# Attention phase: the turn of the scanned products into key-major layout, split into two 64-query row halves of the tensor array, with the layouts and semaphores of R, rt and RT that go with it

A Trainium2 kernel in raw Bass, reviewed for correctness before it was run.

## The reference

~~~python
import math
import jax, jax.numpy as jnp
from jax import lax
import numpy as np
D_MODEL = 1024
BATCH = 1
SEQ = 4096
DEPTH = 1
CHUNK = 64
D_MIX = D_MODEL
SB_HEADS = 8
SB_HEAD_DIM = 64
SB_WIDTH = SB_HEADS * SB_HEAD_DIM
LRU_WIDTH = D_MIX - SB_WIDTH
LRU_BLOCKS = 8
LRU_BLOCK_W = LRU_WIDTH // LRU_BLOCKS
CONV_W = 4
RG_C = 8.0
Q_BLOCK = 128
N_GROUPS = 4
EXPERTS_PER_GROUP = 8
N_EXPERTS = N_GROUPS * EXPERTS_PER_GROUP
TOP_K_FINE = 2
D_EXPERT = 512
EPS = 1e-6
IN_COLS = 3 * SB_WIDTH + 2 * LRU_WIDTH
kernel_name = "hymba_stickbreak_rglru_hiermoe"
def _rms(x, g):
    xf = x.astype(jnp.float32)
    y = xf * lax.rsqrt(jnp.mean(xf * xf, axis=-1, keepdims=True) + EPS)
    return (y * g.astype(jnp.float32)).astype(x.dtype)
def _stick_breaking(q, k, v):
    b, h, s, d = q.shape
    nb = s // Q_BLOCK
    scale = 1.0 / math.sqrt(d)
    qb = q.reshape(b, h, nb, Q_BLOCK, d).transpose(2, 0, 1, 3, 4)
    key_pos = jnp.arange(s)
    def one_block(args):
        q_blk, blk = args
        t_pos = blk * Q_BLOCK + jnp.arange(Q_BLOCK)
        mask = key_pos[None, :] < t_pos[:, None]
        z = jnp.einsum('bhqd,bhkd->bhqk', q_blk, k).astype(jnp.float32) * scale
        log_nb_raw = jax.nn.log_sigmoid(-z)
        log_b = z + log_nb_raw
        log_nb = jnp.where(mask, log_nb_raw, 0.0)
        excl = lax.cumsum(log_nb, axis=3, reverse=True) - log_nb
        a = jnp.where(mask, jnp.exp(log_b + excl), 0.0)
        return jnp.einsum('bhqk,bhkd->bhqd', a.astype(v.dtype), v)
    out = lax.map(one_block, (qb, jnp.arange(nb)))
    return out.transpose(1, 0, 3, 2, 4).reshape(b, s, h * d)
def _causal_dwconv(x, w, bias):
    c = x.shape[-1]
    y = lax.conv_general_dilated(
        x, w.reshape(CONV_W, 1, c).astype(x.dtype), window_strides=(1,),
        padding=[(CONV_W - 1, 0)], dimension_numbers=('NWC', 'WIO', 'NWC'),
        feature_group_count=c)
    return y + bias
def _rglru(xc, w_rgate, b_rgate, w_igate, b_igate, lam):
    b, s, c = xc.shape
    xb = xc.reshape(b, s, LRU_BLOCKS, LRU_BLOCK_W)
    r = jax.nn.sigmoid(jnp.einsum('bsnc,ncd->bsnd', xb, w_rgate).reshape(b, s, c) + b_rgate)
    i = jax.nn.sigmoid(jnp.einsum('bsnc,ncd->bsnd', xb, w_igate).reshape(b, s, c) + b_igate)
    log_a = RG_C * r.astype(jnp.float32) * jax.nn.log_sigmoid(lam.astype(jnp.float32))
    a = jnp.exp(log_a)
    mult = jnp.sqrt(-jnp.expm1(2.0 * log_a))
    u = mult * (i * xc).astype(jnp.float32)
    def combine(left, right):
        a1, b1 = left
        a2, b2 = right
        return a1 * a2, a2 * b1 + b2
    _, hseq = lax.associative_scan(combine, (a, u), axis=1)
    return hseq.astype(xc.dtype)
def _hier_moe(u, w_group, b_group, w_fine, b_fine, w_e_gate, w_e_up, w_e_down):
    b, s, d = u.shape
    n = b * s
    xt = u.reshape(n, d)
    g_logits = (xt @ w_group + b_group).astype(jnp.float32)
    g_probs = jax.nn.softmax(g_logits, axis=-1)
    g_idx = jnp.argmax(g_probs, axis=-1)
    g_p = jnp.take_along_axis(g_probs, g_idx[:, None], axis=-1)
    f_logits = (xt @ w_fine + b_fine).astype(jnp.float32).reshape(n, N_GROUPS, EXPERTS_PER_GROUP)
    f_logits = jnp.take_along_axis(f_logits, g_idx[:, None, None], axis=1)[:, 0]
    f_probs = jax.nn.softmax(f_logits, axis=-1)
    top_p, top_i = lax.top_k(f_probs, TOP_K_FINE)
    top_p = top_p / jnp.sum(top_p, axis=-1, keepdims=True)
    weights = (g_p * top_p).reshape(-1)
    expert_ids = (g_idx[:, None] * EXPERTS_PER_GROUP + top_i).reshape(-1).astype(jnp.int32)
    order = jnp.argsort(expert_ids)
    tok = order // TOP_K_FINE
    xs = xt[tok]
    sizes = jnp.bincount(expert_ids, length=N_EXPERTS).astype(jnp.int32)
    hg = lax.ragged_dot(xs, w_e_gate, sizes)
    hu = lax.ragged_dot(xs, w_e_up, sizes)
    ys = lax.ragged_dot(jax.nn.silu(hg) * hu, w_e_down, sizes)
    ys = ys * weights[order][:, None].astype(ys.dtype)
    out = jnp.zeros((n, d), ys.dtype).at[tok].add(ys)
    return out.reshape(b, s, d).astype(u.dtype)
def setup_inputs(seed: int = 0) -> dict:
    key = jax.random.key(seed)
    ks = jax.random.split(key, 24)
    f32 = jnp.float32
    nrm = lambda k, shp, fan: jax.random.normal(k, shp, f32) * (fan ** -0.5)
    u_dec = jax.random.uniform(ks[10], (LRU_WIDTH,), f32, 0.9, 0.999)
    a0 = u_dec ** (1.0 / RG_C)
    lam = jnp.log(a0) - jnp.log1p(-a0)
    return {
        "x": jax.random.normal(ks[0], (BATCH, SEQ, D_MODEL), f32),
        "norm1_g": 1.0 + 0.05 * jax.random.normal(ks[1], (D_MODEL,), f32),
        "w_in": nrm(ks[2], (D_MODEL, IN_COLS), D_MODEL),
        "conv_w": nrm(ks[3], (CONV_W, LRU_WIDTH), CONV_W),
        "conv_b": 0.02 * jax.random.normal(ks[4], (LRU_WIDTH,), f32),
        "w_rgate": nrm(ks[5], (LRU_BLOCKS, LRU_BLOCK_W, LRU_BLOCK_W), LRU_BLOCK_W),
        "b_rgate": 0.02 * jax.random.normal(ks[6], (LRU_WIDTH,), f32),
        "w_igate": nrm(ks[7], (LRU_BLOCKS, LRU_BLOCK_W, LRU_BLOCK_W), LRU_BLOCK_W),
        "b_igate": 0.02 * jax.random.normal(ks[8], (LRU_WIDTH,), f32),
        "lam": lam,
        "sb_norm_g": 1.0 + 0.05 * jax.random.normal(ks[9], (SB_WIDTH,), f32),
        "lru_norm_g": 1.0 + 0.05 * jax.random.normal(ks[11], (LRU_WIDTH,), f32),
        "w_out": nrm(ks[12], (D_MIX, D_MODEL), D_MIX),
        "norm2_g": 1.0 + 0.05 * jax.random.normal(ks[13], (D_MODEL,), f32),
        "w_group": nrm(ks[14], (D_MODEL, N_GROUPS), D_MODEL),
        "b_group": 0.01 * jax.random.normal(ks[15], (N_GROUPS,), f32),
        "w_fine": nrm(ks[16], (D_MODEL, N_EXPERTS), D_MODEL),
        "b_fine": 0.01 * jax.random.normal(ks[17], (N_EXPERTS,), f32),
        "w_e_gate": nrm(ks[18], (N_EXPERTS, D_MODEL, D_EXPERT), D_MODEL),
        "w_e_up": nrm(ks[19], (N_EXPERTS, D_MODEL, D_EXPERT), D_MODEL),
        "w_e_down": nrm(ks[20], (N_EXPERTS, D_EXPERT, D_MODEL), D_EXPERT),
        "final_g": 1.0 + 0.05 * jax.random.normal(ks[21], (D_MODEL,), f32),
    }
def reference(x, norm1_g, w_in, conv_w, conv_b, w_rgate, b_rgate, w_igate, b_igate, lam,
              sb_norm_g, lru_norm_g, w_out, norm2_g, w_group, b_group, w_fine, b_fine,
              w_e_gate, w_e_up, w_e_down, final_g):
    b, s, _ = x.shape
    h = x
    for _layer in range(DEPTH):
        u = _rms(h, norm1_g)
        proj = u @ w_in
        q, k, v, x_lru, g_lru = jnp.split(
            proj, [SB_WIDTH, 2 * SB_WIDTH, 3 * SB_WIDTH, 3 * SB_WIDTH + LRU_WIDTH], axis=-1)
        to_heads = lambda t: t.reshape(b, s, SB_HEADS, SB_HEAD_DIM).transpose(0, 2, 1, 3)
        out_sb = _stick_breaking(to_heads(q), to_heads(k), to_heads(v))
        xc = _causal_dwconv(x_lru, conv_w, conv_b)
        out_lru = _rglru(xc, w_rgate, b_rgate, w_igate, b_igate, lam) * jax.nn.gelu(g_lru, approximate=True)
        mixed = jnp.concatenate([_rms(out_sb, sb_norm_g), _rms(out_lru, lru_norm_g)], axis=-1)
        h = h + mixed @ w_out
        h = h + _hier_moe(_rms(h, norm2_g), w_group, b_group, w_fine, b_fine,
                          w_e_gate, w_e_up, w_e_down)
    return _rms(h, final_g)
_drawn_inputs = setup_inputs
def setup_inputs(seed=0):
    import zlib
    import numpy as np
    out = dict(_drawn_inputs(seed))
    spreads = {}
    factors = {'b_rgate': 6.326, 'b_igate': 5.089, 'b_group': 58.7, 'b_fine': 5.428}
    for name, (base, spread) in spreads.items():
        noise = np.random.default_rng([zlib.crc32(name.encode()), seed]).standard_normal(out[name].shape)
        drawn = base * np.exp(spread * noise) if base else spread * noise
        out[name] = __import__('jax').numpy.asarray(drawn.astype(out[name].dtype))
    for name, factor in factors.items():
        out[name] = (out[name] * factor).astype(out[name].dtype)
    return out
~~~

## The kernel before

This version passed the check below.

Parts that the change does not touch are left out, as marked.

~~~python
from contextlib import ExitStack
import numpy as np
import concourse.bass as bass
from concourse import mybir
F32 = mybir.dt.float32
F32R = mybir.dt.float32r
BF16 = mybir.dt.bfloat16
I32 = mybir.dt.int32
U32 = mybir.dt.uint32
ALU = mybir.AluOpType
ACT = mybir.ActivationFunctionType
AX = mybir.AxisListType
P = 128
D = 1024
S = 4096
DC = D // P
GT = 512
NG = S // GT
TT = GT // P
NT = S // P
HD = 64
W_SB = 512
W_LRU = 512
NP = W_SB // P
NL = W_LRU // P
CONV = 4
RG_C = 8.0
EPS = 1e-6
NGRP = 4
EPG = 8
NE = NGRP * EPG
DE = 512
FC = DE // P
TOPK = 2
MAX_TILES = S * TOPK // P + NE
WIDE = MAX_TILES + 2
MATRICES = 3
WM = D * DE // P
LEAD = 2
PIECES = 4
MASKED = -1e30
def alloc(nc, ctx):
    held = []
    def sem(name):
        held.append(nc.alloc_semaphore(name))
# ... lines 46 to 51 left out
    sb = lambda name, shape, dt=F32: ctx.enter_context(nc.sbuf_tensor(name, shape, dt))
    ps = lambda name, shape, dt=F32: ctx.enter_context(nc.psum_tensor(name, shape, dt))
    return sb, ps, sem
def hold(engine, k, semaphore, value):
    engine.wait_ge(semaphore, value)
    engine.sem_inc(k.passed, 1)
def f32(ap):
    return ap.bitcast(F32)
def constants(nc, k, io):
    with ExitStack() as ctx:
# ... lines 62 to 95 left out
        def _(dve):
            dve.wait_ge(selected, 1)
            nc.vector.tensor_copy(k.ident_r[:], k.ident[:]).then_inc(filled, 1)
            dve.wait_ge(filled, 2)
class NormedGroups:
# ... lines 101 to 123 left out
    def norm(self, act, G):
        nc = self.nc
        for t in range(TT):
            act.wait_ge(self.x_loaded[t], G * 16 + 16)
            if t > 0:
                act.wait_ge(self.squared, G * TT + t)
            nc.scalar.activation(self.junk[:], self.x[:, t, :], ACT.Square,
                                 accum_out=self.sumsq[:, t:t + 1]).then_inc(self.squared, 1)
        act.wait_ge(self.squared, G * TT + TT)
        nc.scalar.activation(self.rms[:], self.sumsq[:], ACT.Sqrt, scale=1.0 / D,
                             bias=self.k.eps[:]).then_inc(self.rms_ready, 1)
    def scale(self, dve, G):
        nc = self.nc
        if not self.normed:
            dve.wait_ge(self.rms_ready, G + 1)
            nc.vector.reciprocal(self.k.rinv[:, bass.ds(G * TT, TT)], self.rms[:]).then_inc(self.rinv_ready, 1)
            dve.wait_ge(self.rinv_ready, G + 1)
        for t in range(TT):
# ... lines 142 to 145 left out
    def transpose(self, pe, G, c):
        nc = self.nc
        if c == 0:
            pe.wait_ge(self.x_scaled, G * TT + TT)
        pe.wait_ge(self.lo_ready, G * DC + c + 1)
        for t in range(TT):
# ... lines 152 to 219 left out
def qkv(nc, k, io):
    with ExitStack() as outer:
        sb, ps, sem = alloc(nc, outer)
        weights = SplitWeights(nc, io.w_in[:, 0:3 * W_SB], 3 * W_SB, sb, sem, "qkv_")
        with ExitStack() as ctx:
# ... lines 225 to 249 left out
            def _(pool):
# ... lines 251 to 255 left out
                pool.wait_ge(k.spare_filled, 16 * (MAX_TILES - S * TOPK // P))
            @block.tensor
            def _(pe):
                with pe.Fori(0, NG) as G:
# ... lines 260 to 267 left out
                    for j in range(NP):
                        pe.wait_ge(dv_ready, G * NP + j + 1)
                        pe.wait_ge(dv_staged, G * NP + j + 1)
                        for b in range(TT):
                            last = nc.tensor.transpose(dv_tr[j % 2][:, b * P:(b + 1) * P],
                                                       dv[:, j, b * P:(b + 1) * P], k.ident[:])
                        last.then_inc(dv_transposed, 1)
                    for j in range(NP):
                        pe.wait_ge(qk_low, G * 8 + j + 5)
                        ug.product(pe, G, out[j], weights, W_SB + j * P, range(DC)).then_inc(qk_done, 1)
            def split_high(act, G, m):
                act.wait_ge(qk_done, G * 8 + m + 1)
                act.wait_ge(qk_stored[m % 4], G * 64 + (m // 4) * 32 + 32)
                nc.scalar.activation(st_hi[m % 4][:], out[m % 4][:], ACT.Copy).then_inc(qk_high, 1)
            def act_group(act, G, last):
                for j in range(NP):
                    act.wait_ge(v_done, G * NP + j + 1)
                    act.wait_ge(v_carried, G * NP + j + 1)
                    nc.scalar.activation(v[:, j, 1:GT + 1], out[j][:], ACT.Copy).then_inc(v_copied, 1)
                    if j == 1 and not last:
                        ug.norm(act, G + 1)
                for m in range(4):
                    split_high(act, G, m)
                for j in range(NP):
                    act.wait_ge(dv_transposed, G * NP + j + NP + 1)
                    act.wait_ge(dv_stored[j % 2], G * 32 + (j // 2) * 16 + 16)
                    nc.scalar.activation(st_dv[j % 2][:], dv_tr[j % 2][:], ACT.Copy).then_inc(dv_staged, 1)
                for m in range(4, 8):
                    split_high(act, G, m)
# ... lines 297 to 309 left out
            def dve_group(dve, G, last):
                for j in range(NP):
                    dve.wait_ge(v_copied, G * NP + j + 1)
                    dve.wait_ge(dv_transposed, G * NP + j + 1)
                    nc.vector.tensor_tensor(dv[:, j, :], v[:, j, 0:GT], v[:, j, 1:GT + 1],
                                            ALU.subtract).then_inc(dv_ready, 1)
                    nc.vector.tensor_copy(k.v_last[:, bass.ds(G * TT + j * NT, TT)], v[:, j, P::P])
                    dve.wait_ge(dv_ready, G * NP + j + 1)
                    nc.vector.tensor_copy(v[:, j, 0:1], v[:, j, GT:GT + 1]).then_inc(v_carried, 1)
                    if j == 1 and not last:
                        ug.scale(dve, G + 1)
                for m in range(8):
# ... lines 322 to 338 left out
            def store_qk(sp, G, m):
                dst_hi, dst_lo = (io.q_hi, io.q_lo) if m < 4 else (io.k_hi, io.k_lo)
                hold(sp, k, qk_low, G * 8 + m + 5)
                rows = slice((m % 4) * P, (m % 4 + 1) * P)
                sp.dma_start(dst_hi[rows, bass.ds(G * GT, GT)], f32(st_hi[m % 4][:])).then_inc(qk_stored[m % 4], 16)
                sp.dma_start(dst_lo[rows, bass.ds(G * GT, GT)], f32(st_lo[m % 4][:])).then_inc(qk_stored[m % 4], 16)
            def sp_group(sp, G, last):
# ... lines 346 to 349 left out
                for j in range(NP):
                    hold(sp, k, dv_staged, G * NP + j + 3)
                    dst = io.dv[bass.ds(G * GT, GT), j * P:(j + 1) * P].rearrange("(b p) c -> p b c", p=P)
                    sp.dma_start(dst, st_dv[j % 2][:].rearrange("p (b c) -> p b c", b=TT)).then_inc(dv_stored[j % 2], 16)
                for m in range(4, 8):
                    store_qk(sp, G, m)
# ... lines 356 to 370 left out
def lru(nc, k, io):
    with ExitStack() as outer:
# ... lines 373 to 377 left out
        with ExitStack() as ctx:
# ... lines 379 to 385 left out
            H = CONV - 1
# ... lines 387 to 422 left out
            def sp_stores(sp, G):
                for j in range(NL):
                    hold(sp, k, out_ready, G * NL + j + NL + 1)
                    sp.dma_start(io.mix_t[W_SB + j * P:W_SB + (j + 1) * P, bass.ds(G * GT, GT)],
                                 sq[:, j, :]).then_inc(stored[j], 16)
            @block.sync
            def _(sp):
# ... lines 430 to 433 left out
                for n, src in enumerate((io.w_rgate, io.w_igate)):
                    for half in range(2):
                        lanes = slice(64 * half, 64 * half + 64)
                        sp.dma_start(gates[lanes, n, :, 64 * half:64 * half + 64],
                                     src.rearrange("(j half) c d -> half c j d", half=2)[half]).then_inc(gates_loaded, 16)
                weights.load(sp)
# ... lines 440 to 445 left out
                for s in stored:
                    sp.wait_ge(s, 16 * (NG + 1))
            @block.tensor
            def _(pe):
                pe.wait_ge(gates_loaded, 64)
                with pe.Fori(0, NG) as G:
# ... lines 452 to 459 left out
                    for j in range(NL):
                        pe.wait_ge(xc_ready, G * NL + j + 1)
                        for n, free in enumerate((r_ready, i_ready)):
                            pe.wait_ge(free, G * NL + j + 1)
                            nc.tensor.matmul(gate_out[n][:], gates[:, n, j, :], xc[:, 1, j, :],
                                             start=True, stop=True).then_inc(gate_done, 1)
            def act_middle(act, G):
                for j in range(NL):
                    act.wait_ge(x_done, G * NL + j + 1)
                    act.wait_ge(x_carried, G * NL + j + 1)
                    nc.scalar.activation(xl[:, j, H:], out[j][:], ACT.Copy).then_inc(x_copied, 1)
                for j in range(NL):
                    act.wait_ge(g_done, G * NL + j + 1)
# ... lines 473 to 575 left out
                dve.sem_inc(ug.lo_ready, 2)
                dve.sem_inc(g_ready, NL)
                dve.sem_inc(out_ready, NL)
                dve.sem_inc(r_ready, 1)
                dve.sem_inc(i_ready, 1)
                dve.sem_inc(th_ready, NL)
                dve.sem_inc(h_ready, NL)
                dve.sem_inc(in_ready, NL)
                dve.sem_inc(ix_ready, NL)
                ug.scale(dve, 0)
                first_low(dve, weights, ug)
                dve_middle(dve, 0, False)
                with dve.Fori(1, NG - 1) as G:
                    ug.low(dve, G)
                    dve_tail(dve, G - 1)
                    dve_middle(dve, G, False)
                ug.low(dve, NG - 1)
                dve_tail(dve, NG - 2)
                dve_middle(dve, NG - 1, True)
                dve_tail(dve, NG - 1)
            @block.gpsimd
            def _(pool):
                nc.gpsimd.memset(gates[:], 0.0).then_inc(cleared, 1)
                with pool.Fori(0, NG) as G:
                    for j in range(NL):
                        pool.wait_ge(a_ready, G * NL + j + 1)
                        pool.wait_ge(stored[j], G * 16 + 16)
                        nc.gpsimd.tensor_tensor(sq[:, j, :], a[:, j, :], a[:, j, :], ALU.mult).then_inc(sq_ready, 1)
                    for j in range(NL):
                        pool.wait_ge(m_ready, G * NL + j + 1)
                        pool.wait_ge(ix_ready, G * NL + j + NL + 1)
                        nc.gpsimd.tensor_tensor(sq[:, j, :], th[:, j, :], ig[:, j, :], ALU.mult).then_inc(in_ready, 1)
def attention(nc, k, io):
    units = [(G, c) for G in range(NG - 1, -1, -1) for c in range(G, -1, -1)]
    U = len(units)
    K = 4 * U
    SCORE_LEAD, TURN_LEAD = 8, 2
    scale = HD ** -0.5
    with ExitStack() as ctx:
        sb, ps, sem = alloc(nc, ctx)
        q_hi, q_lo = sb("att_q_hi", [P, S], F32R), sb("att_q_lo", [P, S], F32R)
        k_hi, k_lo = sb("att_k_hi", [P, S], F32R), sb("att_k_lo", [P, S], F32R)
        dv = sb("att_dv", [P, NT, P])
        stay = sb("att_stay", [P, 4, 2 * GT])
        R = sb("att_R", [P, 3, 2, TT, GT])
        RT = sb("att_RT", [P, 2, 4, GT])
        stage = sb("att_stage", [P, 2, GT])
        z = [ps(f"att_z{i}", [P, 2 * GT]) for i in range(2)]
        rt = [ps(f"att_rt{i}", [P, GT]) for i in range(2)]
        out = [ps(f"att_out{i}", [P, GT]) for i in range(2)]
        chunk_loaded = [sem(f"att_chunk_loaded{g}") for g in range(NG)]
        z_done = sem("att_z_done")
        stay_ready = sem("att_stay_ready")
        scanned = sem("att_scanned")
        rt_done = [sem(f"att_rt_done{h}") for h in range(2)]
        rt_copied = [sem(f"att_rt_copied{h}") for h in range(2)]
        av_done = sem("att_av_done")
        out_copied = sem("att_out_copied")
        stored = [sem(f"att_stored{i}") for i in range(2)]
        LOADS = 5
        block = ctx.enter_context(nc.Block())
        def unit_of(step):
            G, c = units[step % K // 4]
            return G, c, step % 4
        def bank_of(G):
            return (NG - 1 - G) % 2
        def load_pair(sp, hp, g, pairs):
            cols = slice(g * GT, (g + 1) * GT)
            for dst, src in pairs:
                sp.dma_start(f32(dst[:, cols]), src[bass.ds(hp * P, P), cols]).then_inc(chunk_loaded[g], 16)
        def load_queries(sp, hp, g):
            load_pair(sp, hp, g, ((q_hi, io.q_hi), (q_lo, io.q_lo)))
        def load_keys(sp, hp, g):
            load_pair(sp, hp, g, ((k_hi, io.k_hi), (k_lo, io.k_lo)))
            cols = slice(g * GT, (g + 1) * GT)
            sp.dma_start(dv[:, g * TT:(g + 1) * TT, :],
                         io.dv[cols, bass.ds(hp * P, P)].rearrange("(t p) c -> p t c", p=P)).then_inc(chunk_loaded[g], 16)
        @block.sync
        def _(sp):
            for g in range(NG - 1, -1, -1):
                load_keys(sp, 0, g)
                load_queries(sp, 0, g)
            with sp.Fori(1, NP) as hp:
                for g in range(NG - 1, -1, -1):
                    hold(sp, k, av_done, 4 + (hp - 1) * K + 4 * (units.index((g, g)) + 1))
                    load_keys(sp, hp, g)
                    if g > 0:
                        hold(sp, k, av_done, 4 + (hp - 1) * K + 4 * (units.index((g, 0)) + 1))
                    load_queries(sp, hp, g)
        def keys_of(c, G, qt):
            return (qt + 1) * P if c == G else GT
        def query_start(c, G, s):
            return s * P if c == G else 0
        def scores(pe, hp, step):
            G, c, s = unit_of(step)
            if s == 0 and (c == G or G == NG - 1):
                pe.wait_ge(chunk_loaded[c], (hp + step // K) * 16 * LOADS + 16 * LOADS)
            for t in (step, step + 1):
                qt = t % 4
                width = keys_of(c, G, qt)
                keys, rows = slice(c * GT, c * GT + width), slice(G * GT + qt * P, G * GT + (qt + 1) * P)
                pe.wait_ge(stay_ready, hp * K + t + 1)
                for n, (a, b) in enumerate(((q_hi, k_hi), (q_lo, k_hi), (q_hi, k_lo))):
                    for h in range(2):
                        lanes = slice(h * HD, (h + 1) * HD)
                        last = nc.tensor.matmul(z[t % 2][:, h * GT:h * GT + width], a[lanes, rows], b[lanes, keys],
                                                start=(n == 0), stop=(n == 2 and c != G))
                        if n == 2 and c != G:
                            last.then_inc(z_done, 1)
            if c == G:
                for t in (step, step + 1):
                    width = keys_of(c, G, t % 4)
                    for h in range(2):
                        nc.tensor.matmul(z[t % 2][:, h * GT + width - P:h * GT + width], k.ident_bf[:], k.mask[:],
                                         start=False, stop=True).then_inc(z_done, 1)
        def transposes(pe, hp, step):
            G, c, s = unit_of(step)
            n = step // 4
            for h in range(2):
                pe.wait_ge(scanned, 8 + hp * 8 * U + 8 * n + 7 + h)
                pe.wait_ge(rt_copied[h], hp * K + step + 1)
                for qt in range(query_start(c, G, s) // P, TT):
                    last = nc.tensor.transpose(rt[h][:, qt * P:(qt + 1) * P], R[:, n % 3, h, qt, s * P:(s + 1) * P],
                                               k.ident[:])
                last.then_inc(rt_done[h], 1)
        def values(pe, hp, step):
            G, c, s = unit_of(step)
            if c == G and s == 0:
                pe.wait_ge(out_copied, hp * NG + (NG - 1 - G) + 1)
            for h in range(2):
                pe.wait_ge(rt_copied[h], hp * K + step + 2)
            queries = slice(query_start(c, G, s), GT)
            for h in range(2):
                last = nc.tensor.matmul(out[bank_of(G)][h * HD:(h + 1) * HD, queries], dv[:, c * TT + s, h * HD:(h + 1) * HD],
                                        RT[:, h, s, queries], start=(c == G and s == 0), stop=(c == 0 and s == 3))
            last.then_inc(av_done, 1)
        def pe_pair(pe, hp, i, end):
            if 0 <= 2 * i + TURN_LEAD < end:
                transposes(pe, hp, 2 * i + TURN_LEAD)
            if 2 * i + SCORE_LEAD < end:
                scores(pe, hp, 2 * i + SCORE_LEAD)
            if 0 <= 2 * i + TURN_LEAD < end:
                transposes(pe, hp, 2 * i + TURN_LEAD + 1)
            if i >= 0:
                for step in (2 * i, 2 * i + 1):
                    values(pe, hp, step)
        def over_heads(engine, pair):
            for i in range(-SCORE_LEAD // 2, 0):
                pair(engine, 0, i, K)
            with engine.Fori(0, NP - 1) as hp:
                for i in range(K // 2):
                    pair(engine, hp, i, 2 * K)
            for i in range(K // 2):
                pair(engine, NP - 1, i, K)
        @block.tensor
        def _(pe):
            over_heads(pe, pe_pair)
        def sigmoids(act, hp, step):
            G, c, s = unit_of(step)
            act.wait_ge(z_done, hp * 2 * K + 2 * step + 2)
            act.wait_ge(scanned, hp * 2 * K + 2 * step + 2)
            width = keys_of(c, G, s)
            pair = lambda tile: tile.rearrange("p (h n) -> p h n", h=2)[:, :, 0:width]
            done = nc.scalar.activation(pair(stay[:, step % 4, :]), pair(z[step % 2][:]), ACT.Sigmoid, scale=-scale)
            done.then_inc(stay_ready, 1)
        def turned(act, hp, step):
            G, c, s = unit_of(step)
            queries = slice(query_start(c, G, s), GT)
            for h in range(2):
                act.wait_ge(rt_done[h], 12 + hp * K + step + 1)
                if h == 0:
                    act.wait_ge(av_done, hp * K + step + 1)
                nc.scalar.activation(RT[:, h, s, queries], rt[h][:, queries], ACT.Copy).then_inc(rt_copied[h], 1)
        def results(act, hp, step):
            G, c, s = unit_of(step)
            if s != 3 or c != 0:
                return
            j = NG - 1 - G
            act.wait_ge(av_done, 4 + hp * K + step + 1)
            act.wait_ge(stored[bank_of(G)], hp * 16 * (NG // 2) + 16 * (j // 2) + 16)
            for qt in range(TT):
                cols = slice(qt * P, (qt + 1) * P)
                done = nc.scalar.activation(stage[:, bank_of(G), cols], out[bank_of(G)][:, cols], ACT.Identity,
                                            bias=k.v_last[:, bass.ds(hp * NT + G * TT + qt, 1)])
            done.then_inc(out_copied, 1)
            act.wait_ge(out_copied, 2 + hp * NG + j + 1)
            act.dma_start(io.mix_t[bass.ds(hp * P, P), G * GT:(G + 1) * GT],
                          stage[:, bank_of(G), :]).then_inc(stored[bank_of(G)], 16)
        def act_pair(act, hp, i, end):
            for half in range(2):
                if 0 <= 2 * i + TURN_LEAD < end:
                    turned(act, hp, 2 * i + TURN_LEAD + half)
                if 2 * i + SCORE_LEAD < end:
                    sigmoids(act, hp, 2 * i + SCORE_LEAD + half)
            if i >= 0:
                results(act, hp, 2 * i + 1)
        @block.scalar
        def _(act):
            for s in stored:
                act.sem_inc(s, 16)
            over_heads(act, act_pair)
            for s in stored:
                act.wait_ge(s, 16 * (NP * NG // 2 + 1))
        def scans(dve, hp, step):
            G, c, s = unit_of(step)
            n = step // 4
            dve.wait_ge(stay_ready, 2 + hp * K + step + 1)
            width = keys_of(c, G, s)
            for h in range(2):
                dve.wait_ge(rt_done[h], hp * K + 4 * n + 4)
                if c == G:
                    initial = 1.0
                else:
                    dve.wait_ge(scanned, 8 + hp * 8 * U + 8 * (n - 1) + 2 * s + h + 1)
                    initial = R[:, (n - 1) % 3, h, s, 0:1]
                src = stay[:, step % 4, h * GT:h * GT + width]
                nc.vector.tensor_tensor_scan(R[:, n % 3, h, s, 0:width][:, ::-1], src[:, ::-1], src[:, ::-1],
                                             initial, ALU.mult, ALU.bypass).then_inc(scanned, 1)
        def dve_pair(dve, hp, i, end):
            for step in (2 * i, 2 * i + 1):
                if step + SCORE_LEAD < end:
                    scans(dve, hp, step + SCORE_LEAD)
        @block.vector
        def _(dve):
            dve.sem_inc(stay_ready, 2)
            dve.sem_inc(scanned, 8)
            dve.sem_inc(av_done, 4)
            dve.sem_inc(out_copied, 2)
            for h in range(2):
                dve.sem_inc(rt_done[h], 12)
                dve.sem_inc(rt_copied[h], 1)
            over_heads(dve, dve_pair)
def mix(nc, k, io):
    with ExitStack() as outer:
        sb, ps, sem = alloc(nc, outer)
        weights = SplitWeights(nc, io.w_out, D, sb, sem, "mix_", gain=k.g_mix)
        with ExitStack() as ctx:
            sb, ps, sem = alloc(nc, ctx)
            RING = 4
            NR = NGRP + NE
            w_router = sb("mix_w_router", [P, DC, NR])
            g_norm2 = sb("mix_g_norm2", [P, D])
            raw = sb("mix_raw", [P, RING, DC, P])
            hi = sb("mix_hi", [P, RING, DC, P], F32R)
            lo = sb("mix_lo", [P, RING, DC, P], F32R)
            sq = sb("mix_sq", [P, 2, DC, P])
            sq2 = sb("mix_sq2", [P, 2, DC // 2, P])
            x = sb("mix_x", [P, RING, D])
            h = sb("mix_h", [P, RING, D])
            u2 = sb("mix_u2", [P, RING, D])
            u2_t = sb("mix_u2_t", [P, 2, DC, P])
            junk = sb("mix_junk", [P, D])
            rms, rinv = sb("mix_rms", [P, 2]), sb("mix_rinv", [P, 2])
            sum2, rms2, rinv2 = sb("mix_sum2", [P, 1]), sb("mix_rms2", [P, 1]), sb("mix_rinv2", [P, 1])
            half_out = [[ps(f"mix_out{half}{n}", [P, GT]) for n in range(2)] for half in range(2)]
# ... lines 831 to 862 left out
            def load(sp, G, t):
                T = G * RING + t
# ... lines 865 to 867 left out
            def sp_group(sp, G, first, last):
                for t in range(RING):
                    T = G * RING + t
                    hold(sp, k, h_ready, T * 2 + 4)
                    if not last:
                        load(sp, G + 1, t)
                    hold(sp, k, u2_ready, T + 2)
                    sp.dma_start(io.h[bass.ds(T * P, P), :], h[:, t, :]).then_inc(stored[t], 16)
                    sp.dma_start(io.u2[bass.ds(T * P, P), :], u2[:, t, :]).then_inc(stored[t], 16)
# ... lines 877 to 891 left out
            def pool_group(pool, G, first, last):
                for t in range(RING):
                    T = G * RING + t
# ... lines 895 to 901 left out
            def pe_transposes(pe, T, t):
                pe.wait_ge(u2_ready, T + 2)
                pe.wait_ge(u2_t_ready, T + 1)
                for c in range(DC):
                    last = nc.tensor.transpose(tr[c // 4][:, (c % 4) * P:(c % 4 + 1) * P], u2[:, t, c * P:(c + 1) * P],
                                               k.ident[:])
                last.then_inc(u2_transposed, 1)
            def pe_logits(pe, T, t):
                pe.wait_ge(u2_t_ready, T + 2)
                pe.wait_ge(logits_ready, T + 1)
                for c in range(DC):
                    last = nc.tensor.matmul(logits[:], u2_t[:, t % 2, c, :], w_router[:, c, :],
                                            start=(c == 0), stop=(c == DC - 1))
                last.then_inc(logits_done, 1)
            def pe_group(pe, G, first, last):
                for t in range(RING):
                    T = G * RING + t
                    before = not (first and t == 0)
                    pe.wait_ge(sq2_ready, T + 3)
                    pe.wait_ge(rms_ready, T + 1)
                    for half in range(2):
                        for c in range(NP // 2):
                            end = nc.tensor.matmul(sums[:, half:half + 1], sq2[:, t % 2, half * NP // 2 + c, :], k.ones[:],
                                                   start=(c == 0), stop=(c == NP // 2 - 1))
                    end.then_inc(sums_done, 1)
                    pe.wait_ge(lo_ready, T + 1)
                    for half in range(2):
                        if not before:
                            pe.wait_ge(weights.low_ready, (half + 1) * DC // 2)
                        for n in range(2):
                            pe.wait_ge((half_ready, h_ready)[half], T * 2 + n + 1)
                            for c in range(half * NP, half * NP + NP):
                                for m, (a, w) in enumerate(((hi, weights.hi), (lo, weights.hi), (hi, weights.lo))):
                                    end = nc.tensor.matmul(half_out[half][n][:], a[:, t, c, :],
                                                           w[:, c, n * GT:(n + 1) * GT],
                                                           start=(c == half * NP and m == 0),
                                                           stop=(c == half * NP + NP - 1 and m == 2))
                            end.then_inc((first_done, second_done)[half], 1)
                        if half == 0 and before:
                            pe_transposes(pe, T - 1, (t - 1) % RING)
                    if before:
                        pe_logits(pe, T - 1, (t - 1) % RING)
            @block.tensor
            def _(pe):
                pe.wait_ge(params, 48)
# ... lines 947 to 949 left out
            def act_inputs(act, G, t):
                T = G * RING + t
                act.wait_ge(raw_loaded[t], G * 16 + 16)
                act.wait_ge(second_done, T * 2 + 2)
                nc.scalar.activation(hi[:, t, :, :], raw[:, t, :, :], ACT.Copy).then_inc(hi_ready, 1)
                act.wait_ge(sq2_ready, T + 1)
                nc.scalar.activation(sq[:, t % 2, :, :], raw[:, t, :, :], ACT.Square).then_inc(sq_ready, 1)
            def act_u2_t(act, T, t):
                act.wait_ge(u2_transposed, T + 1)
                act.wait_ge(logits_done, T + 1)
                for i in range(2):
                    end = nc.scalar.activation(u2_t[:, t % 2, 4 * i:4 * i + 4, :], tr[i][:].rearrange("p (c n) -> p c n", c=4), ACT.Copy)
                end.then_inc(u2_t_ready, 1)
            def act_group(act, G, first, last):
                for t in range(RING):
                    T = G * RING + t
# ... lines 966 to 970 left out
                    elif not last:
                        act_inputs(act, G + 1, 0)
                    if not (first and t == 0):
                        act_u2_t(act, T - 1, (t - 1) % RING)
                    act.wait_ge(h_ready, T * 2 + 4)
# ... lines 976 to 987 left out
            def dve_low(dve, G, t):
                T = G * RING + t
# ... lines 990 to 994 left out
            def dve_group(dve, G, first, last):
                for t in range(RING):
                    T = G * RING + t
# ... lines 998 to 1003 left out
                    for n in range(2):
                        cols = slice(n * GT, (n + 1) * GT)
                        dve.wait_ge(first_done, T * 2 + n + 1)
                        nc.vector.scalar_tensor_tensor(h[:, t, cols], half_out[0][n][:], rinv[:, 0:1], x[:, t, cols],
# ... lines 1008 to 1012 left out
                    for n in range(2):
                        cols = slice(n * GT, (n + 1) * GT)
                        dve.wait_ge(second_done, T * 2 + n + 1 + 2 * RING)
                        dve.wait_ge(half_ready, T * 2 + n + 3)
                        nc.vector.scalar_tensor_tensor(h[:, t, cols], half_out[1][n][:], rinv[:, 1:2], h[:, t, cols],
                                                       ALU.mult, ALU.add).then_inc(h_ready, 1)
                    if not (first and t == 0):
                        dve_logits(dve, T - 1)
                    dve.wait_ge(rms2_ready, T + 2)
# ... lines 1022 to 1037 left out
class ExpertWeights:
# ... lines 1039 to 1048 left out
    def load(self, sp, e):
        for m in range(MATRICES):
            if not isinstance(e, int):
                hold(sp, self.k, self.low_ready[m], e * PIECES)
            elif e > 0:
                sp.wait_ge(self.low_ready[m], e * PIECES)
            one = self.src[m][bass.ds(e, 1)].rearrange("e (c p) n -> p (e c) n", p=P)
            sp.dma_start(self.raw[:, m, :].rearrange("p (c n) -> p c n", c=self.chunks[m]), one).then_inc(self.loaded[m], 16)
    def high(self, act, m, e):
        act.wait_ge(self.loaded[m], e * 16 + 16)
        for i in range(PIECES):
            cols = slice(i * WM // PIECES, (i + 1) * WM // PIECES)
            self.nc.scalar.activation(self.hi[:, m, cols], self.raw[:, m, cols], ACT.Copy).then_inc(self.high_ready[m], 1)
    def low(self, engine, m, e, pieces=range(PIECES)):
        for i in pieces:
            cols = slice(i * WM // PIECES, (i + 1) * WM // PIECES)
            engine.wait_ge(self.high_ready[m], e * PIECES + i + 1)
            engine.tensor_tensor(self.lo[:, m, cols], self.raw[:, m, cols], f32(self.hi[:, m, cols]),
# ... lines 1067 to 1072 left out
def route(nc, k, io):
    with ExitStack() as ctx:
        sb, ps, sem = alloc(nc, ctx)
        NR = NGRP + NE
# ... lines 1077 to 1083 left out
        fine = [fines[:, i, :].rearrange("p (t e) -> p t e", e=NE) for i in range(TOPK)]
        top, first = [small(f"top{i}") for i in range(TOPK)], [small(f"first{i}") for i in range(TOPK)]
        hots = sb("rt_hots", [P, TOPK, NT * NE])
        hot = [hots[:, i, :].rearrange("p (t e) -> p t e", e=NE) for i in range(TOPK)]
# ... lines 1088 to 1101 left out
        BT = 8
# ... lines 1103 to 1136 left out
        def _(act):
# ... lines 1138 to 1141 left out
            for m in range(MATRICES):
                weights.high(act, m, 0)
        @block.tensor
        def _(pe):
            pe.wait_ge(both_ready, 1)
            for i in range(2):
                nc.tensor.matmul(prefix[i][:], k.before[:], both[:, i * GT:(i + 1) * GT], start=True, stop=True)
            for i in range(2):
                last = nc.tensor.matmul(total[i][:], k.ones_bf[:], both[:, i * GT:(i + 1) * GT], start=True, stop=True)
            last.then_inc(counted, 1)
            for turn in range(TOPK * NT // BT):
                pe.wait_ge(hot_ready, turn + 1)
                for t in range(BT):
                    last = nc.tensor.matmul(place[:], lane_hot[:, turn % 2, t, :], row_hot[:, turn % 2, t, :],
                                            start=(turn == 0 and t == 0), stop=(turn == TOPK * NT // BT - 1 and t == BT - 1))
                last.then_inc(placed, 1)
            pe.wait_ge(facts_ready, 1)
            for i in range(2):
                last = nc.tensor.matmul(tables[0:1, i * P:(i + 1) * P], tile_facts[:, i:i + 1], k.ident[:], start=True, stop=True)
            last.then_inc(tables_done, 1)
        @block.vector
        def _(dve):
# ... lines 1164 to 1170 left out
            V = nc.vector
# ... lines 1172 to 1257 left out
def experts(nc, k, io):
    with ExitStack() as ctx:
# ... lines 1260 to 1351 left out
        def x_high(act, T, half):
            nc.scalar.activation(x_hi[:, 4 * half:4 * half + 4, :], x_tr[half][:].rearrange("p (c n) -> p c n", c=4),
                                 ACT.Copy).then_inc(x_hi_ready[half], 1)
        def x_low(dve, half):
            chunks = slice(4 * half, 4 * half + 4)
# ... lines 1357 to 1359 left out
        def _(act):
# ... lines 1361 to 1364 left out
            with act.Fori(0, tiles(act)) as T:
# ... lines 1366 to 1373 left out
                for half in range(2):
                    act.wait_ge(h_transposed[half], T + 2)
                    nc.scalar.activation(h_hi[:, 2 * half:2 * half + 2, :], h_tr[half].rearrange("p (f n) -> p f n", f=2),
                                         ACT.Copy).then_inc(h_hi_ready[half], 1)
                for half in range(2):
                    act.wait_ge(x_transposed[half], T + 2)
# ... lines 1380 to 1384 left out
                act.wait_ge(y_stored, T * 16 + 16)
                nc.scalar.activation(y[:, 0:GT], down[0][:], ACT.Copy).then_inc(y_ready[0], 1)
                for half in range(2):
                    act.wait_ge(y_ready[half], T + 2)
# ... lines 1389 to 1436 left out
def combine(nc, k, io):
    with ExitStack() as ctx:
        sb, ps, sem = alloc(nc, ctx)
        RING = 4
# ... lines 1441 to 1464 left out
        def sp_group(sp, G, first, last):
            for t in range(RING):
                T = G * RING + t
# ... lines 1468 to 1482 left out
        def pool_group(pool, G, first, last):
            for t in range(RING):
                T = G * RING + t
# ... lines 1486 to 1496 left out
        def act_group(act, G, first, last):
            for t in range(RING):
                T = G * RING + t
# ... lines 1500 to 1509 left out
        def dve_group(dve, G, first, last):
            for t in range(RING):
                T = G * RING + t
# ... lines 1513 to 1534 left out
def build(nc, io):
    scratch = lambda name, shape, dt=F32: nc.dram_tensor("s_" + name, shape, dt, kind="Internal").ap()
# ... lines 1537 to 1571 left out
INPUTS = ["x", "norm1_g", "w_in", "conv_w", "conv_b", "w_rgate", "b_rgate", "w_igate", "b_igate", "lam",
          "sb_norm_g", "lru_norm_g", "w_out", "norm2_g", "w_group", "b_group", "w_fine", "b_fine",
          "w_e_gate", "w_e_up", "w_e_down", "final_g"]
def kernel(**inputs):
# ... lines 1576 to 1580 left out
    for name in INPUTS:
# ... lines 1582 to 1585 left out
        ap = nc.dram_tensor("in_" + name, a.shape, mybir.dt.from_np(a.dtype), kind="ExternalInput").ap()
        io.__dict__[name] = ap
    io.out = nc.dram_tensor("out", (batch * S, D), F32, kind="ExternalOutput").ap()
# ... lines 1589 to 1592 left out
~~~

## The change

The attention phase turns each 128 by 128 block of `R` from query-major to key-major before the value product. The change does each turn as two 64-row transposes, one on lanes 0–63 and one on lanes 64–127, so that the two row halves of the tensor array can work at the same time. Each half gets a PSUM bank of its own, holding both heads, and ScalarE copies a bank for both heads at once into an `RT` whose query axis is split as tile, half, lane. The semaphores `rt_done` and `rt_copied` are now counted per half instead of per head.

~~~diff
--- before.py
+++ after.py
@@ -617,12 +617,12 @@
         k_hi, k_lo = sb("att_k_hi", [P, S], F32R), sb("att_k_lo", [P, S], F32R)
         dv = sb("att_dv", [P, NT, P])
         stay = sb("att_stay", [P, 4, 2 * GT])
         R = sb("att_R", [P, 3, 2, TT, GT])
-        RT = sb("att_RT", [P, 2, 4, GT])
+        RT = sb("att_RT", [P, 2, 4, TT, 2, HD])
         stage = sb("att_stage", [P, 2, GT])
         z = [ps(f"att_z{i}", [P, 2 * GT]) for i in range(2)]
-        rt = [ps(f"att_rt{i}", [P, GT]) for i in range(2)]
+        rt = [ps(f"att_rt{half}", [P, 2, TT, HD]) for half in range(2)]
         out = [ps(f"att_out{i}", [P, GT]) for i in range(2)]
         chunk_loaded = [sem(f"att_chunk_loaded{g}") for g in range(NG)]
         z_done = sem("att_z_done")
         stay_ready = sem("att_stay_ready")
@@ -690,15 +690,19 @@
                                          start=False, stop=True).then_inc(z_done, 1)
         def transposes(pe, hp, step):
             G, c, s = unit_of(step)
             n = step // 4
+            hold(pe, k, scanned, 8 + hp * 8 * U + 8 * n + 8)
+            for half in range(2):
+                hold(pe, k, rt_copied[half], hp * K + step + 1)
             for h in range(2):
-                pe.wait_ge(scanned, 8 + hp * 8 * U + 8 * n + 7 + h)
-                pe.wait_ge(rt_copied[h], hp * K + step + 1)
                 for qt in range(query_start(c, G, s) // P, TT):
-                    last = nc.tensor.transpose(rt[h][:, qt * P:(qt + 1) * P], R[:, n % 3, h, qt, s * P:(s + 1) * P],
-                                               k.ident[:])
-                last.then_inc(rt_done[h], 1)
+                    for half in range(2):
+                        lanes = slice(half * HD, (half + 1) * HD)
+                        last = nc.tensor.transpose(rt[half][:, h, qt, :], R[lanes, n % 3, h, qt, s * P:(s + 1) * P],
+                                                   k.ident[lanes, lanes])
+                        if h == 1 and qt == TT - 1:
+                            last.then_inc(rt_done[half], 1)
         def values(pe, hp, step):
             G, c, s = unit_of(step)
             if c == G and s == 0:
                 pe.wait_ge(out_copied, hp * NG + (NG - 1 - G) + 1)
@@ -706,9 +710,9 @@
                 pe.wait_ge(rt_copied[h], hp * K + step + 2)
             queries = slice(query_start(c, G, s), GT)
             for h in range(2):
                 last = nc.tensor.matmul(out[bank_of(G)][h * HD:(h + 1) * HD, queries], dv[:, c * TT + s, h * HD:(h + 1) * HD],
-                                        RT[:, h, s, queries], start=(c == G and s == 0), stop=(c == 0 and s == 3))
+                                        RT[:, h, s].rearrange("p t half q -> p (t half q)")[:, queries], start=(c == G and s == 0), stop=(c == 0 and s == 3))
             last.then_inc(av_done, 1)
         def pe_pair(pe, hp, i, end):
             if 0 <= 2 * i + TURN_LEAD < end:
                 transposes(pe, hp, 2 * i + TURN_LEAD)
@@ -739,14 +743,14 @@
             done = nc.scalar.activation(pair(stay[:, step % 4, :]), pair(z[step % 2][:]), ACT.Sigmoid, scale=-scale)
             done.then_inc(stay_ready, 1)
         def turned(act, hp, step):
             G, c, s = unit_of(step)
-            queries = slice(query_start(c, G, s), GT)
-            for h in range(2):
-                act.wait_ge(rt_done[h], 12 + hp * K + step + 1)
-                if h == 0:
+            first = query_start(c, G, s) // P
+            for half in range(2):
+                act.wait_ge(rt_done[half], 12 + hp * K + step + 1)
+                if half == 0:
                     act.wait_ge(av_done, hp * K + step + 1)
-                nc.scalar.activation(RT[:, h, s, queries], rt[h][:, queries], ACT.Copy).then_inc(rt_copied[h], 1)
+                nc.scalar.activation(RT[:, :, s, first:, half, :], rt[half][:, :, first:, :], ACT.Copy).then_inc(rt_copied[half], 1)
         def results(act, hp, step):
             G, c, s = unit_of(step)
             if s != 3 or c != 0:
                 return
@@ -780,10 +784,11 @@
             G, c, s = unit_of(step)
             n = step // 4
             dve.wait_ge(stay_ready, 2 + hp * K + step + 1)
             width = keys_of(c, G, s)
+            for half in range(2):
+                dve.wait_ge(rt_done[half], hp * K + 4 * n + 4)
             for h in range(2):
-                dve.wait_ge(rt_done[h], hp * K + 4 * n + 4)
                 if c == G:
                     initial = 1.0
                 else:
                     dve.wait_ge(scanned, 8 + hp * 8 * U + 8 * (n - 1) + 2 * s + h + 1)
~~~

## The check

The check is the build for the chip, then a run in the instruction-level simulator with its race detector on. The run must end, and the outputs must be finite and agree with the reference within bounds. The ways it can end:

A. it passes
B. a data race: two accesses to the same memory (SBUF, PSUM or DRAM) that nothing orders, a PSUM bank conflict among them
C. a semaphore race: a wait that different increments can meet, or an increment or clear that is not ordered with a wait and can change what the wait sees
D. deadlock or hang: instructions wait on each other for ever, whether the build finds the cycle, the simulator stops, or the run times out
E. NaN or inf turns up in an output or on the way
F. wrong values: finite, but they differ from the reference by more than the check allows
G. a read of memory that was never written or still holds another tile's data, or an access out of bounds
H. the build refuses the kernel: no space, an operand or instruction that the hardware rules do not allow, or a check of the builder such as low-precision accumulation
I. the chip stops the program with an error

## The review, before the run

**PSUM banks, row tiles.** `rt[half]` is `[P, 2, TT, HD]`, which is 2·4·64 = 512 fp32, one bank. With `z` (four banks) and `out` (two) the total stays at eight. Lanes 0–63 write only `rt[0]` and lanes 64–127 only `rt[1]`. The Trainium skill's PSUM page says different row tiles must not write one bank at the same time, and this layout avoids that. ScalarE may read `rt[0]` while TensorE finishes `rt[1]`, but those are different banks.

**Shapes of the transpose.** The input `R[lanes, n % 3, h, qt, s * P:(s + 1) * P]` is [64 queries, 128 keys]. `k.ident[lanes, lanes]` is a 64×64 identity on the same start partition, and the output `rt[half][:, h, qt, :]` is [128, 64]. `scores` already runs K=64 products at partition 64, though in float32r. A plain fp32 transpose at that offset is new here, but no stated rule forbids it.

**`rt_done`.** The increment sits under `if h == 1 and qt == TT - 1`. `qt` always ends at 3, so each half gets exactly one per step, on its own last transpose. `turned` waits `12 + hp * K + step + 1` against the seed of 12, so this step is complete for that half.

**`rt` reuse.** `rt_copied` is seeded with 1. `hold(pe, k, rt_copied[half], hp * K + step + 1)` therefore needs every copy through step−1, for both halves, before any write.

**R reuse.** Each head's block is now read by both halves. `scans` waits on both `rt_done` semaphores at `hp * K + 4 * n + 4` before either head's write. Less the seed, that is 4(n−2) steps, so unit n−3 is fully turned. U = 36 is divisible by 3, so `n % 3` continues correctly across head pairs. Steps that run past K keep `n = step // 4` without a wrap, matching the counts.

**R readiness.** `scanned` gains 8 per unit over a seed of 8. The wait `8 + hp * 8 * U + 8 * n + 8` covers both heads; the old h=0 wait was one lower.

**RT.** The size is unchanged at 4096 floats per partition. The flattened index is t·128 + half·64 + q, the original query order, so `[:, queries]` picks the same columns. On diagonal units `first = s`: transposes, copy and product all start at tile s, so no unwritten PSUM or `RT` is read. `values` waits for both `rt_copied` at `step + 2` before its first product. Slot reuse is guarded by `av_done` at `hp * K + step + 1`, seed 4, so step−4 is consumed. The half=1 copy follows that wait in ScalarE's program order.

**Deadlock.** `transposes(2i+2)` at the start of a unit needs scans through step 2i+5, whose scores went out two pairs earlier. `transposes(2i+3)` needs only `turned(2i+2)`, which needs `values(2i-2)` from the previous pair. By their `rt_done` wait, scans at 2i+8 need turns through 2i−1 at most. No edge closes a cycle.

**`k.passed`.** TensorE now increments it too, 3·4·144 = 1728 times beside SyncE. No visible line waits on it; `scanned` already reaches 1160. The hidden allocation and any clear cannot be checked.

**Access patterns.** The copy has three free dims on each side, [2, 4−first, 64], with equal shapes. Merging `p t half q` is contiguous.

**Numerics.** The transpose moves fp32 values through an identity as before, and the value product is the same.

**Least trusted.** The write `RT[:, :, s, first:, half, :]` is strided over both heads and spans other slots' addresses while `values` reads those slots. The bytes are disjoint, so only a detector that used bounding ranges would object. Second is the fp32 transpose on lanes 64–127 against a builder rule.

Chances: A 83%, B 5%, C 2%, D 2%, E 1%, F 2%, G 1%, H 3%, I 1%.

Forecast: A

## The result

The version passed the check. It also gave the right result on a Trainium2 chip.

## An earlier try

An earlier version of this change failed with a data race:

~~~text
PsumBankConflict: PSUM bank conflict (core 0): PE WRITE(att_rt0) and the earlier PE WRITE(att_rt0) both use PSUM bank 4, partitions 0-31, and nothing orders them: the earlier instruction is PE instruction #4589 and engine PE is only synchronized with PE instructions through #4576. PSUM collision: two Tensor Engine matmuls from different row tiles (stationary operands at SBUF partitions 0 and 64, tiling mode 64x128) write the same PSUM bank quadrant (partitions 0-127 and 0-127) without ordering. The PE array runs different row tiles of one tiling mode concurrently; on trn2 this is NRT error 1004 (PSUM_COLLISION) at 4 or more fp32 columns per matmul and silently wrong sums at 1-2 columns. Order the two with a semaphore wait, or put them on different banks. (neuron-cc's scheduler fences such pairs, in a pass concourse does not run; Tile serializes the accesses to each PSUM bank.)
[cut]
~~~

From that version to this one:

~~~diff
--- before.py
+++ after.py
@@ -612,22 +612,22 @@
     SCORE_LEAD, TURN_LEAD = 8, 2
     scale = HD ** -0.5
     with ExitStack() as ctx:
         sb, ps, sem = alloc(nc, ctx)
         q_hi, q_lo = sb("att_q_hi", [P, S], F32R), sb("att_q_lo", [P, S], F32R)
         k_hi, k_lo = sb("att_k_hi", [P, S], F32R), sb("att_k_lo", [P, S], F32R)
         dv = sb("att_dv", [P, NT, P])
         stay = sb("att_stay", [P, 4, 2 * GT])
         R = sb("att_R", [P, 3, 2, TT, GT])
-        RT = sb("att_RT", [P, 2, 4, GT])
+        RT = sb("att_RT", [P, 2, 4, TT, 2, HD])
         stage = sb("att_stage", [P, 2, GT])
         z = [ps(f"att_z{i}", [P, 2 * GT]) for i in range(2)]
-        rt = [ps(f"att_rt{i}", [P, GT]) for i in range(2)]
+        rt = [ps(f"att_rt{half}", [P, 2, TT, HD]) for half in range(2)]
         out = [ps(f"att_out{i}", [P, GT]) for i in range(2)]
         chunk_loaded = [sem(f"att_chunk_loaded{g}") for g in range(NG)]
         z_done = sem("att_z_done")
         stay_ready = sem("att_stay_ready")
         scanned = sem("att_scanned")
         rt_done = [sem(f"att_rt_done{h}") for h in range(2)]
         rt_copied = [sem(f"att_rt_copied{h}") for h in range(2)]
         av_done = sem("att_av_done")
         out_copied = sem("att_out_copied")
@@ -685,41 +685,39 @@
             if c == G:
                 for t in (step, step + 1):
                     width = keys_of(c, G, t % 4)
                     for h in range(2):
                         nc.tensor.matmul(z[t % 2][:, h * GT + width - P:h * GT + width], k.ident_bf[:], k.mask[:],
                                          start=False, stop=True).then_inc(z_done, 1)
         def transposes(pe, hp, step):
             G, c, s = unit_of(step)
             n = step // 4
+            hold(pe, k, scanned, 8 + hp * 8 * U + 8 * n + 8)
+            for half in range(2):
+                hold(pe, k, rt_copied[half], hp * K + step + 1)
             for h in range(2):
-                pe.wait_ge(scanned, 8 + hp * 8 * U + 8 * n + 7 + h)
-                pe.wait_ge(rt_copied[h], hp * K + step + 1)
-            first = query_start(c, G, s) // P
-            for qt in range(first, TT):
-                for turn in range(2):
-                    for h in range(2):
-                        lo = HD * (turn ^ h)
-                        lanes = slice(lo, lo + HD)
-                        last = nc.tensor.transpose(rt[h][:, qt * P + lo:qt * P + lo + HD],
-                                                   R[lanes, n % 3, h, qt, s * P:(s + 1) * P], k.ident[lanes, lanes])
-                        if qt == TT - 1 and turn == 1:
-                            last.then_inc(rt_done[h], 1)
+                for qt in range(query_start(c, G, s) // P, TT):
+                    for half in range(2):
+                        lanes = slice(half * HD, (half + 1) * HD)
+                        last = nc.tensor.transpose(rt[half][:, h, qt, :], R[lanes, n % 3, h, qt, s * P:(s + 1) * P],
+                                                   k.ident[lanes, lanes])
+                        if h == 1 and qt == TT - 1:
+                            last.then_inc(rt_done[half], 1)
         def values(pe, hp, step):
             G, c, s = unit_of(step)
             if c == G and s == 0:
                 pe.wait_ge(out_copied, hp * NG + (NG - 1 - G) + 1)
             for h in range(2):
                 pe.wait_ge(rt_copied[h], hp * K + step + 2)
             queries = slice(query_start(c, G, s), GT)
             for h in range(2):
                 last = nc.tensor.matmul(out[bank_of(G)][h * HD:(h + 1) * HD, queries], dv[:, c * TT + s, h * HD:(h + 1) * HD],
-                                        RT[:, h, s, queries], start=(c == G and s == 0), stop=(c == 0 and s == 3))
+                                        RT[:, h, s].rearrange("p t half q -> p (t half q)")[:, queries], start=(c == G and s == 0), stop=(c == 0 and s == 3))
             last.then_inc(av_done, 1)
         def pe_pair(pe, hp, i, end):
             if 0 <= 2 * i + TURN_LEAD < end:
                 transposes(pe, hp, 2 * i + TURN_LEAD)
             if 2 * i + SCORE_LEAD < end:
                 scores(pe, hp, 2 * i + SCORE_LEAD)
             if 0 <= 2 * i + TURN_LEAD < end:
                 transposes(pe, hp, 2 * i + TURN_LEAD + 1)
             if i >= 0:
@@ -740,24 +738,24 @@
             G, c, s = unit_of(step)
             act.wait_ge(z_done, hp * 2 * K + 2 * step + 2)
             act.wait_ge(scanned, hp * 2 * K + 2 * step + 2)
             width = keys_of(c, G, s)
             pair = lambda tile: tile.rearrange("p (h n) -> p h n", h=2)[:, :, 0:width]
             done = nc.scalar.activation(pair(stay[:, step % 4, :]), pair(z[step % 2][:]), ACT.Sigmoid, scale=-scale)
             done.then_inc(stay_ready, 1)
         def turned(act, hp, step):
             G, c, s = unit_of(step)
-            queries = slice(query_start(c, G, s), GT)
-            for h in range(2):
-                act.wait_ge(rt_done[h], 12 + hp * K + step + 1)
-                if h == 0:
+            first = query_start(c, G, s) // P
+            for half in range(2):
+                act.wait_ge(rt_done[half], 12 + hp * K + step + 1)
+                if half == 0:
                     act.wait_ge(av_done, hp * K + step + 1)
-                nc.scalar.activation(RT[:, h, s, queries], rt[h][:, queries], ACT.Copy).then_inc(rt_copied[h], 1)
+                nc.scalar.activation(RT[:, :, s, first:, half, :], rt[half][:, :, first:, :], ACT.Copy).then_inc(rt_copied[half], 1)
         def results(act, hp, step):
             G, c, s = unit_of(step)
             if s != 3 or c != 0:
                 return
             j = NG - 1 - G
             act.wait_ge(av_done, 4 + hp * K + step + 1)
             act.wait_ge(stored[bank_of(G)], hp * 16 * (NG // 2) + 16 * (j // 2) + 16)
             for qt in range(TT):
                 cols = slice(qt * P, (qt + 1) * P)
@@ -781,20 +779,21 @@
                 act.sem_inc(s, 16)
             over_heads(act, act_pair)
             for s in stored:
                 act.wait_ge(s, 16 * (NP * NG // 2 + 1))
         def scans(dve, hp, step):
             G, c, s = unit_of(step)
             n = step // 4
             dve.wait_ge(stay_ready, 2 + hp * K + step + 1)
             width = keys_of(c, G, s)
+            for half in range(2):
+                dve.wait_ge(rt_done[half], hp * K + 4 * n + 4)
             for h in range(2):
-                dve.wait_ge(rt_done[h], hp * K + 4 * n + 4)
                 if c == G:
                     initial = 1.0
                 else:
                     dve.wait_ge(scanned, 8 + hp * 8 * U + 8 * (n - 1) + 2 * s + h + 1)
                     initial = R[:, (n - 1) % 3, h, s, 0:1]
                 src = stay[:, step % 4, h * GT:h * GT + width]
                 nc.vector.tensor_tensor_scan(R[:, n % 3, h, s, 0:width][:, ::-1], src[:, ::-1], src[:, ::-1],
                                              initial, ALU.mult, ALU.bypass).then_inc(scanned, 1)
         def dve_pair(dve, hp, i, end):
~~~

## Which parts matter

Each of these was run through the same check:

- the change without its part at lines 694 to 700 (from `for h in range(2):`) of the kernel before: was refused by the build ("IndexError: slice (Some(0), Some(128), None) for dimension 1 is out of range [0, 2] for [128, 2, 4, 64] /   line 732, in _: over_heads(pe, pe_pair) /   line 724, in over_heads: pair(engine, 0, i, K)")
- the change without its part at lines 710 to 710 (from `RT[:, h, s, queries], start=(c == G and s == 0), stop=(c == 0 and s ==`) of the kernel before: was refused by the build ("IndexError: slice (Some(0), Some(512), None) for dimension 3 is out of range [0, 4] for [128, 2, 4, 4, 2, 64] /   line 736, in _: over_heads(pe, pe_pair) /   line 731, in over_heads: pair(engine, hp, i, 2 * K)")
- the change without its part at lines 743 to 748 (from `queries = slice(query_start(c, G, s), GT)`) of the kernel before: was refused by the build ("IndexError: slice (Some(0), Some(512), None) for dimension 3 is out of range [0, 4] for [128, 2, 4, 4, 2, 64] /   line 780, in _: over_heads(act, act_pair) /   line 728, in over_heads: pair(engine, 0, i, K)")

## Why

**One bank per row half.** This is the place the earlier try settles. That version wrote `rt[h][:, qt * P + lo:qt * P + lo + HD]` with `lo = HD * (turn ^ h)`, so lanes 0–63 and lanes 64–127 both wrote head h's bank, in different columns. The detector refused it: "two Tensor Engine matmuls from different row tiles (stationary operands at SBUF partitions 0 and 64, tiling mode 64x128) write the same PSUM bank quadrant". Alternating heads only put one transpose between the two writers of `rt[0]`; no wait stood between them, and disjoint columns did not count.

Now `rt[half][:, h, qt, :]` selects the bank by lanes. All writers of one bank share a row tile, and both heads sit in its 2·4·64 = 512 words. The K=64 products of `scores` already keep this rule: lanes `h * HD` write `z` columns from `h * GT`, one bank per head.

**The changed meaning of the semaphores.** `rt_done` and `rt_copied` are indexed by half, and each half carries both heads. The increment sits on `if h == 1 and qt == TT - 1`, so each half gets one per step, on its last transpose. Without the `h == 1` test each half would count twice per step, and `turned` at `12 + hp * K + step + 1` could pass early (not run).

`values` keeps its two waits at `hp * K + step + 2` unchanged. They still suffice because both stand before the first product. Had each head waited only on its own index, head 0's wait would not have covered the columns that the half-1 copy fills. The holds of later `transposes` calls, which stand earlier in TensorE's order, would still have covered every step but the last of the phase (not run).

**Reuse of rt and RT.** With a seed of 1, `rt_copied[half]` at `hp * K + step + 1` needs all copies through step−1. The wait on `av_done` at `hp * K + step + 1`, seed 4, means step−4's product is done. It stands before the half-0 copy, and the half-1 copy follows it on ScalarE.

**R.** `hold(pe, k, scanned, 8 + hp * 8 * U + 8 * n + 8)` needs all eight scans of unit n, both heads. For reuse, `scans` waits for both halves at `hp * K + 4 * n + 4`. For n = 3 and hp = 0 that is 16, less the seed of 12: four steps, so unit 0, which shares slot 0, is turned.

This pair of waits may not be the only order. ScalarE runs `turned` for step−6 before `sigmoids` for a step, and `scans` waits on that sigmoid through `stay_ready`. The old per-head placement might therefore also have passed; this was not run.

**Layout.** The flattened index t·128 + half·64 + q is the old query order, so `[:, queries]` selects the same columns. On diagonal units the transposes, copy and product all begin at tile s.

**Runs with a part left out.** Each of the three stopped in the build with an IndexError, because old slices met the new shapes. They show that the layouts must change together. They say nothing about any wait.

**Not settled.** No run isolates the move from `wait_ge` to `hold` on TensorE, the stricter `scanned` count, or the moved wait in `scans`. No timing is shown, so whether the halves gain speed is open.

## On a chip

The chip run gave the right result, so what remains open is how long it took and whether every run agrees; nothing shown measures either. The hazard that the new banks avoid is one the Trainium skill's PSUM page reports as error 1004, or as silently wrong sums when matmuls are one or two columns wide.

## The review in hindsight

The forecast was right, and the deciding step was the first one: "Lanes 0–63 write only `rt[0]` and lanes 64–127 only `rt[1]`", tied to the rule that different row tiles must not write one bank at the same time. That is exactly the rule the earlier try broke. The counts that followed also hold: one `rt_done` increment per half per step, 4(n−2) turned steps before a slot of `R` is rewritten, and both `rt_copied` waits before the first product.

The choice of least trusted place can be argued with, though nothing the review said there was wrong. It went to the strided `RT` write, whose bytes are disjoint and whose reuse the review had already closed by `av_done`. The bank-by-lanes mapping, which the review had checked first, is where the earlier try failed: there `rt[h]` took the writes of both row halves. The second doubt, an fp32 transpose on lanes 64–127, was fairly left open, as no stated rule settled it; the build and both runs accepted it.

## What to carry to other kernels

When a TensorE operation is split into row halves, list the PSUM bank each half writes. Two row tiles of one tiling mode may not write the same PSUM bank quadrant without a wait or an explicit drain between them, even in disjoint columns, so let the row half choose the bank. When a semaphore array changes what its index means, read every unchanged wait on it again and check that it still covers all the data its reader takes.
